# A change to a kernel

A Trainium2 kernel in Tile. Each change is traced through the code before it is run; then its result is given, and at the end why.

## The inputs

From the reference program:

~~~python
D_MODEL = 1024
BATCH = 1
SEQ = 512
DEPTH = 2
CHUNK = 64
N_EVEN = (DEPTH + 1) // 2
N_ODD = DEPTH // 2
D_FF = 2816
DEEPNORM_ALPHA = (2 * DEPTH) ** 0.25
DEEPNORM_BETA = (8 * DEPTH) ** -0.25
LN_EPS = 1e-5
NEG_INF = -1e30
ATT_HEAD_DIM = 64
ATT_WIDTH = 3 * D_MODEL // 4
ATT_HEADS = ATT_WIDTH // ATT_HEAD_DIM
N_PREV_CHUNKS = 8
N_BAND = N_PREV_CHUNKS + 1
REL_CLIP = 128
SSM_WIDTH = D_MODEL - ATT_WIDTH
SSM_GROUP = 16
SSM_GROUPS = SSM_WIDTH // SSM_GROUP
SSM_STATE = 64
DT_MIN = 1e-3
DT_MAX = 1e-1
POOL_WINDOWS = (2, 4, 8, 16)
POOL_WIDTH = D_MODEL // 2
POOL_GROUP = POOL_WIDTH // len(POOL_WINDOWS)
SGU_WIDTH = D_MODEL - POOL_WIDTH
SGU_CHUNK = 128
SGU_HEADS = 4
SGU_HEAD_DIM = SGU_WIDTH // SGU_HEADS
AB_IN = 3 * ATT_WIDTH + SSM_WIDTH
CD_IN = POOL_WIDTH + 2 * SGU_WIDTH
kernel_name = 'hybrid_chunk_causal_encoder'
_first_inputs = setup_inputs
_narrow_inputs = setup_inputs
~~~

The reference program's inputs, by name, type and shape:

~~~text
x: float32 [1, 512, 1024]
ln_g: float32 [2, 3, 1024]
ln_b: float32 [2, 3, 1024]
ffn_w_gate: float32 [2, 2, 1024, 2816]
ffn_w_up: float32 [2, 2, 1024, 2816]
ffn_w_down: float32 [2, 2, 2816, 1024]
ab_w_in: float32 [1, 1024, 2560]
ab_w_out: float32 [1, 1024, 1024]
att_rel_bias: float32 [1, 12, 257]
ssm_a_re: float32 [1, 16, 64]
ssm_a_im: float32 [1, 16, 64]
ssm_log_dt: float32 [1, 16]
ssm_b_re: float32 [1, 16, 64, 16]
ssm_b_im: float32 [1, 16, 64, 16]
ssm_c_re: float32 [1, 16, 16, 64]
ssm_c_im: float32 [1, 16, 16, 64]
ssm_d: float32 [1, 256]
ssm_w_glu: float32 [1, 256, 256]
ssm_b_glu: float32 [1, 256]
cd_w_in: float32 [1, 1024, 1536]
cd_w_out: float32 [1, 1024, 1024]
pool_w: float32 [1, 4, 128, 128]
pool_scale: float32 [1, 512]
sgu_ln_g: float32 [1, 512]
sgu_ln_b: float32 [1, 512]
sgu_w_s: float32 [1, 4, 128, 128]
sgu_b_s: float32 [1, 4, 128]
~~~

## The kernel

This version passes the check below. Parts that the changes do not touch are left out, as marked.

~~~python
import math
from contextlib import contextmanager
from functools import partial
import concourse.bass as bass
import concourse.tile as tile
from concourse import mybir
from concourse.masks import make_identity
from concourse._compat import with_exitstack
F32 = mybir.dt.float32
F32R = mybir.dt.float32r
I32 = mybir.dt.int32
AF = mybir.ActivationFunctionType
ALU = mybir.AluOpType
P = 128
SEQ = 512
D = 1024
NT = SEQ // P
NK = D // P
DFF = 2816
NF = DFF // P
HEADS = 12
NPAIR = HEADS // 2
AW = 768
G = 16
GH = 16
SCH = 8
NC = SEQ // SCH
ALPHA = float(4 ** 0.25)
EPS = 1e-5
RAW = 4
LATE = 3
WARM = 20
NEG = -1e30
GELU_C = math.sqrt(2.0 / math.pi)
QSLOTS = 9
S5STEPS = (0, 4, 2, 1, 1, 1, 1)
NSLOTS = 14
MAGIC = 12582912.0
# ... lines 39 to 44 left out
class Trunk:
    def __init__(self, ctx, tc):
        self.tc = tc
        self.nc = tc.nc
        self.const = ctx.enter_context(tc.tile_pool(name="const", bufs=1))
        self.ident = self.const.tile([P, P], F32, name="ident")
        make_identity(self.nc, self.ident)
        self.cst = self.const.tile([P, 2], F32, name="cst")
        self.nc.gpsimd.memset(self.cst[:, 0:1], -0.5)
        self.nc.gpsimd.memset(self.cst[:, 1:2], -1.0 / D)
        self.xp = ctx.enter_context(tc.tile_pool(name="xp", bufs=1))
        self.xh = self.xp.tile([P, NK, SEQ], F32R, name="xh")
        self.xl = self.xp.tile([P, NK, SEQ], F32R, name="xl")
        self.w = ctx.enter_context(tc.tile_pool(name="w", bufs=5))
        self.sm = ctx.enter_context(tc.tile_pool(name="sm", bufs=4))
        self.ps = ctx.enter_context(tc.tile_pool(name="psum", bufs=8, space=bass.MemoryType.PSUM))
        self.pending, self.mid = [], []
        self.got, self.coming = [], []
        self.dram = ctx.enter_context(tc.tile_pool(name="dram", bufs=1, space=bass.MemoryType.DRAM))
    @contextmanager
    def as_written(self, *engines, after=()):
        ins = self.nc.cur_bb.bb.instructions
        last = ins[-1]
        yield
        start = next(k for k in reversed(range(len(ins))) if ins[k] is last) + 1
        info = mybir.DependencyInfo(mybir.DependencyClass.NoSync, mybir.DependencyReason.DATA)
        for e in engines:
            todo = [i for i in after if i.engine == e] + [i for i in ins[start:] if i.engine == e]
            for a, b in zip(todo, todo[1:]):
                self.tc.add_manual_dep(b, a.name, info, reason="as_written")
    def bank(self):
        return self.ps.tile([P, 512], F32, tag="ps", name="ps")
    def split(self, src, hi, lo, scale=1.0):
        nc = self.nc
        nc.scalar.activation(out=hi, in_=src, func=AF.Copy, scale=scale)
        if isinstance(scale, float) and scale == 1.0:
            nc.vector.tensor_tensor(out=lo, in0=src, in1=hi.bitcast(F32), op=ALU.subtract)
        else:
            nc.vector.scalar_tensor_tensor(out=lo, in0=src, scalar=scale, in1=hi.bitcast(F32),
                                           op0=ALU.mult, op1=ALU.subtract)
    def load(self, ap, shape):
        if self.got:
            return self.got.pop(0)
        return self.halves(self.fetch(ap, shape), shape)
    def fetch(self, ap, shape):
        raw = self.w.tile([P] + shape, F32, tag="raw", name="raw", bufs=RAW)
        self.nc.sync.dma_start(raw, ap)
        return raw
    def hi_lo(self, shape):
        return [self.w.tile([P] + shape, F32R, tag=n, name=n) for n in ("whi", "wlo")]
    def halves(self, raw, shape):
        hi, lo = self.hi_lo(shape)
        self.split(raw, hi, lo)
        return hi, lo
    def load_next(self):
        if self.coming:
            self.got, got = [], self.got
            got.append(self.load(*self.coming.pop(0)))
            self.got = got
    def mm3(self, ps, ah, al, bh, bl, start, stop, onto=False):
        mm = partial(self.nc.tensor.matmul, skip_group_check=onto)
        mm(ps, ah, bh, start=start, stop=False)
        mm(ps, ah, bl, start=False, stop=False)
        mm(ps, al, bh, start=False, stop=stop)
    def to_xt(self, t, src, hs=(0, 1)):
        for h in hs:
            p = self.bank()
            for j in range(4):
                k = 4 * h + j
                self.nc.tensor.transpose(p[:, j * P:(j + 1) * P], src[:, k * P:(k + 1) * P], self.ident)
            pv = p.rearrange("p (j c) -> p j c", j=4)
            self.split(pv, self.xh[:, 4 * h:4 * h + 4, t * P:(t + 1) * P],
                       self.xl[:, 4 * h:4 * h + 4, t * P:(t + 1) * P])
    def rstd(self, var, scale, eps):
        nc = self.nc
        v = self.sm.tile([P, 2], F32, name="rs")
        nc.gpsimd.tensor_scalar(out=v[:, 0:1], in0=var, scalar1=scale, scalar2=eps, op0=ALU.mult, op1=ALU.add)
        nc.gpsimd.tensor_tensor(out=v[:, 1:2], in0=v[:, 0:1], in1=self.cst[:, 0:1], op=ALU.pow)
        return v[:, 1:2]
    def ln_params(self, g_ap, b_ap, pool=None, tag=None):
        if pool:
            gb = pool.tile([P, 2, D], F32, tag=tag, name="lngb")
            g, b = gb[:, 0], gb[:, 1]
        else:
            g, b = (self.w.tile([P, D], F32, tag="raw", name=n, bufs=RAW) for n in ("lng", "lnb"))
        self.nc.sync.dma_start(g, g_ap.partition_broadcast(P))
        self.nc.sync.dma_start(b, b_ap.partition_broadcast(P))
        return g, b
    def ln_tile(self, t, z, p0, p1, yscale, g, b, out=None, spill=None, keep=False):
        s = self.sm.tile([P, 6], F32, name="st")
        for h, p in enumerate((p0, p1)):
            self.add_to(z[:, h * 512:(h + 1) * 512], p, yscale, s[:, h:h + 1])
        self.ln_rest(t, z, s, (p0, p1), g, b, out, spill, keep)
    def add_to(self, zz, p, scale, total=None):
        self.nc.vector.scalar_tensor_tensor(out=zz, in0=p, scalar=scale, in1=zz, op0=ALU.mult, op1=ALU.add,
                                            **({} if total is None else {"accum_out": total}))
    def ln_rest(self, t, z, s, junk, g, b, out=None, spill=None, keep=False):
# ... lines 142 to 148 left out
        n = self.w.tile([P, D], F32, tag="zf", name="zf", bufs=2)
# ... lines 150 to 159 left out
        def finish():
            self.to_xt(t, n)
            to = n if spill is not None and not keep else z
            nc.scalar.activation(out=to, in_=n, func=AF.Copy, scale=ALPHA)
            if spill is not None:
                nc.sync.dma_start(spill[t], to)
        self.pending.append(finish)
    def flush(self, keep=0):
        while len(self.pending) > keep:
            self.pending.pop(0)()
    def cols(self, bks, stat, a=0, b=SEQ):
        for k in range(NK):
            if k == NK // 2 and self.mid:
                self.mid.pop()()
            for bk, f in bks:
                hi, lo = stat(k, f)
                self.mm3(bk[:, a:b], hi, lo, self.xh[:, k, a:b], self.xl[:, k, a:b], k == 0, k == NK - 1)
    def load_x(self, x, xt):
        w, sync = self.coming, self.nc.sync.dma_start
        def ask(t, h):
            c = slice(512 * h, 512 * h + 512)
            sync(xt[t][:, c], x[t * P:(t + 1) * P, c])
        raw = []
# ... lines 183 to 196 left out
        last = [next(i for i in reversed(ins) if i.engine == e) for e in order]
# ... lines 198 to 204 left out
        for i in [i for i in ins[n:] if i.engine == mybir.EngineType.SP]:
            self.tc.add_manual_dep(i, half.name, info, reason="load_x")
        got = list(self.got)
        def rest():
            with self.as_written(*order, after=last):
                self.split(raw[1], *got[1])
                for t in range(2):
                    self.to_xt(t, xt[t], (1,))
                for i in (2, 3):
                    self.split(raw[i], *got[i])
        self.mid = [rest]
        for t in range(2, NT):
            self.pending.append(lambda t=t: self.to_xt(t, xt[t]))
    def gated(self, fg, wg, wu, keep=1):
        bk, jobs = {}, []
        for m, W in enumerate((wg, wu)):
            Wv = W.rearrange("(k p) f -> p k f", p=P)
            for f in range(2):
                bk[m, f] = self.bank()
            wt = [self.load(Wv[:, kh * 4:kh * 4 + 4, fg * 256:fg * 256 + 256], [4, 256]) for kh in range(2)]
            jobs.append(([(bk[m, f], f) for f in range(2)],
                         lambda k, f, wt=wt: [w[:, k % 4, f * P:f * P + P] for w in wt[k // 4]]))
            if not self.pending:
                self.cols(*jobs.pop())
        if jobs:
            self.cols(*jobs[0], 0, 256)
            self.flush(keep)
            self.mid = [self.flush] if self.pending else []
            self.cols(*jobs[1], 0, 256)
            for m in range(2):
                self.cols(*jobs[m], 256, SEQ)
        return bk
    def plain(self, bk, at, tiles):
        for f in range(2):
            th = at.tile([P, SEQ], F32, name="th")
            self.nc.scalar.activation(out=th, in_=bk[0, f], func=AF.Silu)
            self.nc.vector.tensor_tensor(out=th, in0=th, in1=bk[1, f], op=ALU.mult)
            self.split(th.rearrange("p (a c) -> p a c", a=2), *tiles[f])
    def quarters(self, bk, at, hb):
        for f in range(2):
            th = at.tile([P, SEQ], F32, name="th")
            self.nc.scalar.activation(out=th, in_=bk[0, f], func=AF.Silu)
            self.nc.vector.tensor_tensor(out=hb[:, 1 - f::2], in0=th.rearrange("p (a c) -> p a c", a=2),
                                         in1=bk[1, f].rearrange("p (a c) -> p a c", a=2), op=ALU.mult)
    def blocks(self, hb, sl):
        tt = self.nc.vector.tensor_tensor
        self.split(hb[:, 0:3], sl[:, 0:3], sl[:, 7:10])
        tt(out=hb[:, 2], in0=hb[:, 3], in1=hb[:, 2], op=ALU.subtract)
        tt(out=hb[:, 3], in0=hb[:, 1], in1=hb[:, 3], op=ALU.subtract)
        tt(out=hb[:, 1], in0=hb[:, 2], in1=hb[:, 1], op=ALU.subtract)
        tt(out=hb[:, 0], in0=hb[:, 0], in1=hb[:, 1], op=ALU.add)
        self.split(hb, sl[:, 3:7], sl[:, 10:14])
    def token_sums(self, pool, scratch):
        tt = self.nc.vector.tensor_tensor
        A, B, C = (scratch[:, i * 1024:(i + 1) * 1024].rearrange("p (k c) -> p k c", k=4) for i in range(3))
        tq = [pool.tile([P, 2, 4, 256], F32R, tag=f"t{i}", name=f"t{i}") for i in range(4)]
        def whole(out, i, j):
            q = [x[:, 4 * i:4 * i + 4, 256 * j:256 * j + 256].bitcast(F32) for x in (self.xh, self.xl)]
            tt(out=out, in0=q[0], in1=q[1], op=ALU.add)
        def minus(out, a, b):
            tt(out=out, in0=a, in1=b, op=ALU.subtract)
        def keep(i, src):
            self.split(src, tq[i][:, 0], tq[i][:, 1])
        yield tq
        whole(B, 0, 1)
        whole(A, 0, 0)
        minus(A, B, A)
        keep(0, A)
        whole(C, 1, 1)
        minus(B, C, B)
        yield
        keep(2, B)
        minus(C, C, A)
        keep(1, C)
        whole(A, 1, 0)
        minus(A, C, A)
        keep(3, A)
        yield
    def gated7(self, fg, wg, wu, tq, at, hb, tile):
        tt, act = self.nc.vector.tensor_tensor, self.nc.scalar.activation
        shape = [4, 256]
        X, Y, V, Z = (self.bank() for _ in range(4))
        a11, a12, a21, a22 = (self.fetch(W.rearrange("(k p) f -> p k f", p=P)[:, 4 * kh:4 * kh + 4, fg * 256:fg * 256 + 256],
                                         shape) for W in (wg, wu) for kh in range(2))
        def xq(i, j):
            return [x[:, 4 * i:4 * i + 4, 256 * j:256 * j + 256] for x in (self.xh, self.xl)]
        def part(bk, w, b, start=True):
            for r in range(2):
                for k in range(4):
                    c = slice((1 - r) * P, (2 - r) * P)
                    self.mm3(bk[:, r * 256:r * 256 + 256], w[0][:, k, c], w[1][:, k, c], b[0][:, k], b[1][:, k],
                             start and r == k == 0, k == 3, True)
# ... lines 297 to 302 left out
        g = [at.tile([P, SEQ], F32, name="th") for _ in range(2)]
# ... lines 304 to 325 left out
        def two(x):
            return x.rearrange("p (r c) -> p r c", r=2)
# ... lines 328 to 331 left out
    def seven(self, js, slots, xt, wd, tile):
        nc = self.nc
        tt = nc.vector.tensor_tensor
        wv = wd.rearrange("(j two p) d -> two p j d", two=2, p=P)
        b11, b12, b21, b22 = (wv[i][:, :, c:c + 512] for i in range(2) for c in (0, 512))
        units = [js[i:i + 2] for i in range(0, len(js), 2)]
        Y, Z, X, V = ([self.bank() for _ in range(2)] for _ in range(4))
        def part(b, banks, u, w, start, stop, onto=False):
            hi, lo = w
            for i, j in enumerate(u):
                for t in range(2):
                    c = slice(t * P, t * P + P)
                    self.mm3(banks[t], slots[j][:, b, c], slots[j][:, 7 + b, c], hi[:, i], lo[:, i],
                             start and i == 0, stop and i == len(u) - 1, onto)
        def take(banks, half, col, scale):
            for t in range(2):
                self.add_to(xt[2 * half + t][:, col * 512:col * 512 + 512], banks[t], scale)
        held = []
        for u in units:
            shape, rows = [len(u), 512], slice(u[0], u[-1] + 1)
            at_end = u is units[0], u is units[-1]
            w11, w12 = (tile(n, shape) for n in ("b11", "b12"))
            w21 = self.fetch(b21[:, rows], shape)
            p2 = self.halves(w21, shape)
            nc.sync.dma_start(w11, b11[:, rows])
            p1 = self.halves(w11, shape)
            nc.sync.dma_start(w12, b12[:, rows])
            w22 = self.fetch(b22[:, rows], shape)
            t1 = self.w.tile([P] + shape, F32, tag="raw", name="raw", bufs=RAW)
            tt(out=t1, in0=w11, in1=w12, op=ALU.add)
            tt(out=w12, in0=w12, in1=w22, op=ALU.add)
            tt(out=w11, in0=w11, in1=w12, op=ALU.add)
            tt(out=w21, in0=w21, in1=w11, op=ALU.add)
            q4 = self.halves(w21, shape)
            q5 = self.halves(t1, shape)
            part(0, Y, u, p2, *at_end)
            part(2, Z, u, q4, *at_end)
            part(1, X, u, p1, *at_end)
            part(5, V, u, q5, *at_end)
            held.append((u, shape, rows, w11, w12))
        take(Y, 0, 0, 0.5)
        take(Z, 1, 0, 0.5)
        take(X, 0, 0, 0.5)
        take(V, 1, 1, 0.5)
        for u, shape, rows, w11, w12 in held:
            part(4, X, u, self.halves(w11, shape), False, u is units[-1], True)
        take(X, 0, 1, -0.5)
        for u, shape, rows, w11, w12 in held:
            part(3, V, u, self.load(b22[:, rows], shape), False, u is units[-1], True)
        take(V, 0, 1, 0.5)
        for u, shape, rows, w11, w12 in held:
            part(6, X, u, self.halves(w12, shape), False, u is units[-1], True)
        take(X, 1, 1, -0.5)
        take(X, 1, 0, 0.5)
    def usual(self, Fs, act, wd, res, each, keep=None):
        bk = [[self.bank() for _ in range(2)] for _ in range(NT)]
        def part(F, t, hi, lo, hs=(0, 1)):
            for h in hs:
                c = slice(t % 2 * P, t % 2 * P + P)
                self.mm3(bk[t][h], act[F][0][:, t // 2, c], act[F][1][:, t // 2, c],
                         hi[:, h * 512:h * 512 + 512], lo[:, h * 512:h * 512 + 512], F == Fs[0], F == Fs[-1])
        for F in Fs[:-res]:
            hi, lo = self.load(wd[F * P:F * P + P], [D])
            for t in range(NT):
                part(F, t, hi, lo)
        kept = [(keep or self.load)(wd[F * P:F * P + P], [D]) for F in Fs[-res:]]
        each = each()
        next(each)
        for t in range(NT):
            for h in range(2):
                for r in range(res):
                    part(Fs[-res + r], t, *kept[r], hs=(h,))
                self.flush(1)
            each.send((t, bk[t]))
    def ffn1(self, wg, wu, wd, g_ap, b_ap, spill, fetch, side, cut=5, n7=3, res=4):
        nc, tc = self.nc, self.tc
        n0 = NF // 2 - n7
        with tc.tile_pool(name="act", bufs=1, reuse_waits="tile") as ap, \
                tc.tile_pool(name="at", bufs=2, reuse_waits="tile") as at:
            def tiles(pool, f):
                a = pool.tile([P, 2, 2, SEQ // 2], F32R, name=f"act{f}")
                return a[:, 0], a[:, 1]
            last = {f: tiles(ap, f) for f in range(2 * cut, 2 * n0)}
            with self.as_written(mybir.EngineType.PE):
                with tc.tile_pool(name="act0", bufs=1, reuse_waits="tile") as a0:
                    act = {f: tiles(a0, f) for f in range(2 * cut)}
                    act.update(last)
                    steps = iter(())
                    for fg in range(n0):
                        if fg == 1:
                            steps = side([a0.tile([P, 2048], F32R if i == LATE - 1 else F32, name=f"side{i}")
                                          for i in range(LATE)])
                        if fg:
                            for _ in zip(range(S5STEPS[fg - 1]), steps):
                                pass
                        self.plain(self.gated(fg, wg, wu, 0), at, [act[2 * fg], act[2 * fg + 1]])
                    for _ in steps:
                        pass
                    xt = fetch()
                    def add():
                        t, p = yield
                        while True:
                            for h in range(2):
                                self.add_to(xt[t][:, h * 512:h * 512 + 512], p[h], 0.5)
                            t, p = yield
                    self.usual(range(2 * cut), act, wd, res, add)
                with tc.tile_pool(name="act7", bufs=1, reuse_waits="tile") as a7:
                    slots = {}
                    for fg in range(n0, n0 + n7):
                        slots[fg] = a7.tile([P, 14, 256], F32R, name=f"sl{fg}")
                        hb = a7.tile([P, 4, 256], F32, tag="hb", name="hb")
                        self.quarters(self.gated(fg, wg, wu), at, hb)
                        self.blocks(hb, slots[fg])
                    self.seven(list(range(n0, n0 + n7)), slots, xt, wd,
                               lambda n, shape: a7.tile([P] + shape, F32, tag=f"{n}_{shape[0]}", name=n))
            Fs = range(2 * cut, 2 * n0)
            def norm():
                g, b = self.ln_params(g_ap, b_ap)
                t, p = yield
                while True:
                    if t >= NT - 2:
                        self.load_next()
                    self.ln_tile(t, xt[t], *p, 0.5, g, b, None, spill, True)
                    t, p = yield
            self.usual(Fs, last, wd, res, norm)
    def ffn7(self, xt, wg, wu, wd, g_ap, b_ap, out=None, fetch=None, groups=(3, 3, 3), res=4, sevens=(2, 3, 5, 6, 8, 9, 10)):
        first = [sum(groups[:i]) for i in range(len(groups) + 1)]
        n7 = first[-1]
        with self.tc.tile_pool(name="act", bufs=1, reuse_waits="tile") as ap, \
                self.tc.tile_pool(name="at", bufs=2, reuse_waits="tile") as at:
            slots, act = {}, {}
            def held(n, shape):
                return ap.tile([P] + shape, F32, tag=f"{n}_{math.prod(shape)}", name=n)
            def slot():
                return ap.tile([P, 14, 256], F32R, tag="sl", name="sl", bufs=max(groups))
            with self.as_written(mybir.EngineType.PE):
                scratch = slot().bitcast(F32).rearrange("p a c -> p (a c)")
                sums = self.token_sums(ap, scratch)
                tq = next(sums)
                for fg in range(NF // 2):
                    by7, hb = fg in sevens, None
                    if by7 or fg < n7:
                        hb = at.tile([P, 4, 256], F32, tag="hb", name="hb", bufs=1)
                    if by7:
                        self.gated7(fg, wg, wu, tq, at, hb, held)
                    else:
                        bk = self.gated(fg, wg, wu)
                        if fg < n7:
                            self.quarters(bk, at, hb)
                    sl = slot()
                    if fg < n7:
                        slots[fg] = sl
                        self.blocks(hb, sl)
                    else:
                        for f in range(2):
                            act[2 * fg + f] = [sl[:, 4 * f + 2 * i:4 * f + 2 * i + 2] for i in range(2)]
                        if by7:
                            for f in range(2):
                                self.split(hb[:, 1 - f::2], *act[2 * fg + f])
                        else:
                            self.plain(bk, at, [act[2 * fg], act[2 * fg + 1]])
                    if fg < 2:
                        next(sums)
                    if fg == 0 and fetch is not None:
                        xt = fetch()
                    if fg + 1 in first:
                        self.seven(list(range(first[first.index(fg + 1) - 1], fg + 1)), slots, xt, wd, held)
            n = [0]
            def keep(rows, shape):
                n[0] += 1
                if n[0] % 2 == 0:
                    return self.load(rows, shape)
                w = ap.tile([P, 2] + shape, F32R, tag=f"t{n[0]}", name="kept")
                w = [w[:, i] for i in range(2)]
                self.split(self.fetch(rows, shape), *w)
                return w
            def norm():
                g, b = self.ln_params(g_ap, b_ap, ap, "t0")
                t, p = yield
                while True:
                    if t < NT - 1:
                        self.load_next()
                    self.ln_tile(t, xt[t], *p, 0.5, g, b, None if out is None else out[t * P:(t + 1) * P])
                    t, p = yield
            self.usual(range(2 * n7, NF), act, wd, res, norm, keep)
    def out_proj(self, W, stat, order, get_z, g_ap, b_ap, spill=None):
        Wv = W.rearrange("(c p) d -> p c d", p=P)
        groups = [order[i:i + 2] for i in range(0, 8, 2)]
        res = {}
        ba = []
        def part(bk, t, c, h, hi, lo, i):
            sh, sl = stat[c]
            self.mm3(bk, sh[:, t * P:t * P + P], sl[:, t * P:t * P + P], hi, lo, i == 0, i == 7)
        def fetch(grp, h):
            raw = Wv[:, grp[0]:grp[1] + 1, h * 512:h * 512 + 512]
            return self.load(raw, [2, 512])
        nxt = fetch(groups[0], 0)
        yield
        for gi, grp in enumerate(groups):
            hi, lo = nxt
            if gi == 0:
                ba += [self.bank() for _ in range(NT)]
            for i, c in enumerate(grp):
                for t in range(NT):
                    part(ba[t], t, c, 0, hi[:, i], lo[:, i], gi * 2 + i)
                    if i == 1 and t == 0 and gi < 3:
                        nxt = fetch(groups[gi + 1], 0)
                    yield
        kept = [fetch(grp, 1) for grp in groups]
        g, b = self.ln_params(g_ap, b_ap)
        for t in range(NT):
            bb = self.bank()
            for gi, grp in enumerate(groups):
                hi, lo = kept[gi]
                for i, c in enumerate(grp):
                    part(bb, t, c, 1, hi[:, i], lo[:, i], gi * 2 + i)
                if gi == 1:
                    self.flush(1)
            if t >= NT - 2:
                self.load_next()
            self.ln_tile(t, get_z(t), ba[t], bb, 1.0, g, b, None, spill)
    def gelu2(self, y, out, tmp):
        nc = self.nc
        nc.scalar.activation(out=tmp, in_=y, func=AF.Square)
        nc.vector.tensor_scalar(out=tmp, in0=tmp, scalar1=0.044715, scalar2=1.0, op0=ALU.mult, op1=ALU.add)
        nc.vector.tensor_tensor(out=tmp, in0=tmp, in1=y, op=ALU.mult)
        nc.scalar.activation(out=tmp, in_=tmp, func=AF.Tanh, scale=GELU_C)
        nc.vector.scalar_tensor_tensor(out=out, in0=tmp, scalar=1.0, in1=y, op0=ALU.add, op1=ALU.mult)
# ... lines 560 to 574 left out
    def s5_prepare(self, pk_ap, slots):
        nc = self.nc
        c = self.const
        self.mag8 = c.tile([P, G], F32, name="mag8")
        self.bg = c.tile([P, 2], F32, name="bglu")
        self.s5d = {n: self.dram.tile([P, G * P], F32, name="s5" + n) for n in ("bh", "bl", "ch", "cl", "th", "tl")}
        self.s5r = [self.dram.tile([P, G * NC], F32, name=f"s5r{i}") for i in range(2)]
        self.us_d = self.dram.tile([SEQ, G * GH], F32, name="us_d")
        tt, ts, stt = nc.vector.tensor_tensor, nc.vector.tensor_scalar, nc.vector.scalar_tensor_tensor
        free = [[t, 0] for t in slots[:-1]]
        def take(*shape):
            n = math.prod(shape)
            for f in free:
                if f[1] + n <= 2048:
                    v = f[0][:, f[1]:f[1] + n]
                    f[1] += n
                    names = "abc"[:len(shape)]
                    return v if len(shape) == 1 else v.rearrange(
                        f"p ({' '.join(names)}) -> p {' '.join(names)}", **dict(zip(names, shape)))
            raise ValueError("no room")
        pk = take(3 * G + 4 * G * GH + G + 2)
        nc.sync.dma_start(pk, pk_ap)
        are, aim, ldt = (pk[:, i * G:(i + 1) * G] for i in range(3))
# ... lines 598 to 605 left out
        def unit(cn, sn):
            tt(out=t1, in0=cn, in1=cn, op=ALU.mult)
            tt(out=t2, in0=sn, in1=sn, op=ALU.mult)
            tt(out=t1, in0=t1, in1=t2, op=ALU.add)
            ts(out=t1, in0=t1, scalar1=-0.5, scalar2=1.5, op0=ALU.mult, op1=ALU.add)
            tt(out=cn, in0=cn, in1=t1, op=ALU.mult)
            tt(out=sn, in0=sn, in1=t1, op=ALU.mult)
# ... lines 613 to 627 left out
        def horner(out, coefs):
            ts(out=out, in0=x2, scalar1=coefs[0], scalar2=None, op0=ALU.mult)
            for cf in coefs[1:]:
                stt(out=out, in0=out, scalar=cf, in1=x2, op0=ALU.add, op1=ALU.mult)
# ... lines 632 to 641 left out
        PR = take(G, SCH + 1)
        PI = take(G, SCH + 1)
# ... lines 644 to 649 left out
        def double(R, I, lo, n, a, b):
            r0, i0 = R[:, :, lo:lo + n], I[:, :, lo:lo + n]
            k = lo + n - 1
            rn = R[:, :, k:k + 1].to_broadcast([P, R.shape[1], n])
            im = I[:, :, k:k + 1].to_broadcast([P, R.shape[1], n])
            a, b = a[:, :, 0:n], b[:, :, 0:n]
            tt(out=a, in0=r0, in1=rn, op=ALU.mult)
            tt(out=b, in0=i0, in1=im, op=ALU.mult)
            tt(out=R[:, :, lo + n:lo + 2 * n], in0=a, in1=b, op=ALU.subtract)
            tt(out=a, in0=r0, in1=im, op=ALU.mult)
            tt(out=b, in0=i0, in1=rn, op=ALU.mult)
            tt(out=I[:, :, lo + n:lo + 2 * n], in0=a, in1=b, op=ALU.add)
        for n in (1, 2, 4):
            double(PR, PI, 1, n, u, w)
        RR = take(G, SCH)
        RI = take(G, SCH)
# ... lines 666 to 686 left out
        V = take(G, GH)
        W = take(G, GH)
        X = take(G, GH)
# ... lines 690 to 708 left out
        for _ in range(3):
# ... lines 710 to 724 left out
        yield
        def keep(src, name, gc):
            i = nkeep[0] % 2
            nkeep[0] += 1
            h, l = (slots[-1][:, (2 * i + x) * 512:(2 * i + x + 1) * 512].rearrange("p (g n) -> p g n", g=4) for x in range(2))
            sh4 = [P, 4, P] if len(src.shape) == 3 else None
            hv, lv = (h, l) if sh4 else (x.rearrange("p g (t h) -> p g t h", h=GH) for x in (h, l))
            self.split(src, hv, lv)
            for x, nm in ((h, name + "h"), (l, name + "l")):
                nc.sync.dma_start(self.s5d[nm][:, gc * 512:(gc + 1) * 512],
                                  x.bitcast(F32).rearrange("p g n -> p (g n)"))
        for gc in range(4):
            gs = slice(4 * gc, 4 * gc + 4)
            def bc(x, y, n):
                return x[:, gs].unsqueeze(2).to_broadcast([P, 4, n, GH]), \
                    y[:, gs].unsqueeze(3).to_broadcast([P, 4, n, GH])
# ... lines 741 to 763 left out
    def mix_ab(self, W, Wout, rel, wglu, g_ap, b_ap, xspill, spill):
# ... lines 765 to 767 left out
        with tc.tile_pool(name="m1", bufs=1, reuse_waits="tile") as m1, \
                tc.tile_pool(name="m2", bufs=2, reuse_waits="tile") as m2:
            strips = []
            for i in range(2):
                s = m1.tile([P, 512], F32, name=f"strip{i}")
# ... lines 773 to 776 left out
            def ask(name, c0, n):
                weights[name] = [self.load(Wv[:, k:k + 1024 // n, c0:c0 + n], [1024 // n, n])
                                 for k in range(0, NK, 1024 // n)]
            def ask_qk(w, p):
                ask("qk"[w] + str(p), w * AW + p * P, P)
            def ask_v(r):
                ask(f"v{r}", 2 * AW + r * 256, 256)
            vt = {}
            def values(r, tiles):
                if 2 * r not in vt:
                    for p in (2 * r, 2 * r + 1):
                        vt[p] = m1.tile([P, NT, 4, 64], F32R, tag="vy", name=f"v{p}", bufs=6)
# ... lines 789 to 801 left out
            def qk(p, out):
                for nm, sc in (("q", -0.125), ("k", 1.0)):
# ... lines 804 to 809 left out
                    h = m2.tile([P, SEQ], F32R, tag=nm + "h", name=nm + "h")
                    l = m2.tile([P, SEQ], F32R, tag=nm + "l", name=nm + "l")
# ... lines 812 to 815 left out
            def ask_rp(p):
                weights["rp"] = m1.tile([P, 2, 256], F32, tag="rp", name="rp")
                nc.sync.dma_start(weights["rp"], rel[:, 2 * p:2 * p + 2])
            def strip(n):
                s, rp = strips[n % 2], weights["rp"][:, n % 2]
                ts(out=s[:, 256:448], in0=rp[:, 0:192], scalar1=rp[:, 0:1], scalar2=-1.0,
                   op0=ALU.subtract, op1=ALU.mult)
                ts(out=s[64:128, 448:512], in0=rp[64:128, 192:256], scalar1=rp[64:128, 0:1], scalar2=-1.0,
                   op0=ALU.subtract, op1=ALU.mult)
            def scores(p, q_h, q_l, k_h, k_l, pr):
                pr += [m2.tile([P, 1280], F32, tag="pr", name="pr") for _ in range(2)]
                sums = [self.sm.tile([P, 4], F32, name="sums") for _ in range(2)]
                mx = [self.sm.tile([P, 4], F32, name="mx") for _ in range(2)]
# ... lines 829 to 864 left out
            def weigh(n, pr):
                p, h = n // 2, n % 2
                if h == 0:
                    yf[0] = m1.tile([P, SEQ], F32, tag="yf", name="yf")
                tmp = m1.tile([P, SEQ], F32, tag="ytmp", name="ytmp")
                pv = self.bank()
                wait = []
                def product(parts, ph, pl):
                    for j, o, w in parts:
                        va = vt[p][:, j, 2 * h:2 * h + 2].rearrange("p a d -> p (a d)")
                        nc.tensor.matmul(pv[:, j * P:], va, ph[:, o:o + w], start=j == 0, stop=False)
                        nc.tensor.matmul(pv[:, j * P:], va, pl[:, o:o + w], start=False, stop=j == NT - 1)
                for parts in (((0, 0, 512),), ((1, 0, 384),), ((2, 0, 256), (3, 256, 128))):
                    if len(wait) == 2:
                        product(*wait.pop(0))
                    bk = self.bank()
# ... lines 881 to 885 left out
                    ph = m2.tile([P, SEQ], F32R, tag="ph", name="ph")
                    pl = m2.tile([P, SEQ], F32R, tag="pl", name="pl")
# ... lines 888 to 896 left out
                if h == 1:
                    y = m1.tile([P, 2, SEQ], F32R, tag="vy", name=f"y{p}", bufs=6)
# ... lines 899 to 901 left out
            def s5_in(tiles):
                hl = weights["us"]
                for t in tiles:
                    bk = self.bank()
                    for k in range(NK):
                        hi, lo = hl[k // 4]
                        self.mm3(bk[:, 0:256], self.xh[:, k, t * P:t * P + P], self.xl[:, k, t * P:t * P + P],
                                 hi[:, k % 4], lo[:, k % 4], k == 0, k == NK - 1)
                    ut = m1.tile([P, 256], F32, tag="tg", name="ut", bufs=2)
                    nc.scalar.activation(out=ut, in_=bk[:, 0:256], func=AF.Copy)
                    nc.sync.dma_start(self.us_d[t * P:(t + 1) * P], ut)
            def s5_u(uh, ul):
                zt = self.w.tile([P, SCH, P], F32, tag="zf", name="zt", bufs=2)
                z = m1.tile([P, 8, SCH, GH], F32, tag="sz", name="sz")
# ... lines 916 to 930 left out
            def s5_s():
                sh = m1.tile([P, G, NC], F32R, tag="ssh", name="ssh")
                sl = m1.tile([P, G, NC], F32R, tag="ssl", name="ssl")
                for x in (sh, sl):
                    nc.gpsimd.memset(x.bitcast(F32)[:, :, 0:1], 0.0)
                return sh, sl
            def mats(name, gc, tags=None):
                out = []
                for i, x in enumerate("hl"):
                    if tags:
                        t = m1.tile([P, 4, P], F32R, tag=tags[i], name="st" + x)
                    else:
                        t = m2.tile([P, 4, P], F32R, tag="st" + x, name="st" + x)
                    nc.sync.dma_start(t.bitcast(F32).rearrange("p g n -> p (g n)"),
                                      self.s5d[name + x][:, gc * 512:(gc + 1) * 512])
                    out.append(t)
                return out
            def s5_state(j, uh, ul, sh, sl):
                gs = slice(8 * j, 8 * j + 8)
                rc = m1.tile([P, 512], F32, tag="rc", name="rc")
                rs = m1.tile([P, 512], F32, tag="rs", name="rs")
# ... lines 952 to 963 left out
                a, b, c = (m1.tile([P, 512], F32, tag="t" + x, name="t" + x) for x in "abc")
                yield
                top, bot = slice(0, 64), slice(64, 128)
                def rotate(src, out, tmp, op):
                    tt(out=out, in0=src, in1=rc, op=ALU.mult)
                    yield
                    tt(out=tmp[top], in0=src[bot], in1=rs[bot], op=ALU.mult)
                    yield
                    tt(out=tmp[bot], in0=src[top], in1=rs[top], op=ALU.mult)
                    yield
                    tt(out=out, in0=out, in1=tmp, op=op)
# ... lines 975 to 987 left out
            def ask_out(q, j):
                out_mats.append((mats("t", 2 * j + q), mats("c", 2 * j + q, (("ta", "tb"), ("rc", "rs"))[j])))
            def s5_out(q, uh, ul, sh, sl, z):
                y = m1.tile([P, 512], F32, tag="tg", name="y5", bufs=2)
                t = m1.tile([P, 512], F32, tag="tc", name="t5")
# ... lines 993 to 1008 left out
            def s5_turn(z, gth, banks):
                for q in range(2):
                    bk = self.bank()
                    for t in range(4):
                        nc.tensor.transpose(bk[:, t * P:(t + 1) * P], z[:, 4 * q + t], self.ident)
                    src = bk.rearrange("p (t j c) -> p t j c", j=2, c=NC)
                    banks.append(src)
                    views = [x.rearrange("p j (c t) -> p t j c", t=SCH)[:, 4 * q:4 * q + 4] for x in gth]
                    self.split(src, *views)
                    yield
            def s5_glu(gh, gl, banks):
                hi, lo = weights["glu"]
                yh = m1.tile([P, 2, SEQ], F32R, tag="ssh", name="ybh")
                yl = m1.tile([P, 2, SEQ], F32R, tag="ssl", name="ybl")
                for j in range(2):
# ... lines 1024 to 1029 left out
                    th = m1.tile([P, 512], F32, tag="tg", name="th5", bufs=2)
# ... lines 1031 to 1039 left out
            def every(g):
                for _ in g:
                    pass
# ... lines 1043 to 1055 left out
            u = [m1.tile([P, G, NC], F32R, tag=t, name=t) for t in ("uh", "ul")]
# ... lines 1057 to 1067 left out
            def get_z(t):
                z = m2.tile([P, D], F32, tag="pr", name="z")
                nc.sync.dma_start(z, xspill[t])
                return z
            proj = self.out_proj(Wout, stat, [0, 1, 2, 3, 6, 7, 4, 5], get_z, g_ap, b_ap, spill)
            ss, ys, gth, banks, glu = [], [], [], [], []
            def others(p):
# ... lines 1075 to 1082 left out
                if p == 2:
                    ys.append(m1.tile([P, SCH, P], F32, tag="sz", name="sz"))
# ... lines 1085 to 1089 left out
                if p == 4:
                    yield from values(2, (2, 3))
                    gth.extend(m1.tile([P, 2, SEQ], F32R, tag=t, name="g" + t) for t in ("uh", "ul"))
# ... lines 1093 to 1109 left out
            def ask_glu():
                weights["glu"] = self.load(wglu.rearrange("(k p) f -> p k f", p=P), [2, 256])
# ... lines 1112 to 1146 left out
    def mix_cd(self, W, Wout, pool_w, pool_s, ln2, wsT, b_s, xt, g_ap, b_ap):
# ... lines 1148 to 1150 left out
        PAD = 16
        with tc.tile_pool(name="n1", bufs=1, reuse_waits="tile") as n1, \
                tc.tile_pool(name="n2", bufs=2, reuse_waits="tile") as n2:
# ... lines 1154 to 1162 left out
            lgb = n1.tile([P, 2, 512], F32, name="lgb")
            nc.sync.dma_start(lgb, ln2.partition_broadcast(P))
            bsb = n1.tile([P, 4, P], F32, name="bsb")
            nc.sync.dma_start(bsb, b_s.partition_broadcast(P))
            psc = n1.tile([P, 4], F32, name="psc")
            nc.sync.dma_start(psc, pool_s)
            wsr = n1.tile([P, 4, P], F32, name="wsr")
# ... lines 1170 to 1172 left out
            wsh = n1.tile([P, 4, P], F32R, name="wsh")
            wsl = n1.tile([P, 4, P], F32R, name="wsl")
            self.split(wsr, wsh, wsl)
            pwr = n1.tile([P, 4, P], F32, name="pwr")
            nc.sync.dma_start(pwr, pool_w.rearrange("g c d -> c g d"))
            pwh = n1.tile([P, 4, P], F32R, name="pwh")
            pwl = n1.tile([P, 4, P], F32R, name="pwl")
            self.split(pwr, pwh, pwl)
            inv = n1.tile([P, PAD], F32, name="inv")
            for i in range(PAD):
                nc.gpsimd.memset(inv[:, i:i + 1], 1.0 / (i + 1))
            pad = [n1.tile([P, PAD + SEQ], F32, name=f"pad{i}") for i in range(3)]
            for x in pad:
                nc.gpsimd.memset(x[:, 0:PAD], 0.0)
            vh = [n1.tile([P, 512], F32R, name=f"vh{t}") for t in range(NT)]
            vl = [n1.tile([P, 512], F32R, name=f"vl{t}") for t in range(NT)]
            for t in range(NT):
                v = n2.tile([P, 512], F32, tag="v", name="v")
                tmp = n2.tile([P, 512], F32, tag="vt", name="vt")
                self.gelu2(bks[t], v, tmp)
                st = self.sm.tile([P, 6], F32, name="st1")
                mv = self.sm.tile([P, 2], F32, name="mv")
# ... lines 1195 to 1201 left out
            def cols(c0):
                hi, lo = self.load(Wv[:, :, c0:c0 + P], [NK, P])
                bk = self.bank()
                for k in range(NK):
                    self.mm3(bk, hi[:, k], lo[:, k], self.xh[:, k], self.xl[:, k], k == 0, k == NK - 1)
                return bk
            pooled, ug = {}, {}
            def pool_in(g, bk):
# ... lines 1210 to 1218 left out
                m = n2.tile([P, SEQ], F32, tag="pm", name="pm")
# ... lines 1220 to 1223 left out
                mh = n2.tile([P, SEQ], F32R, tag="mh", name="mh")
                ml = n2.tile([P, SEQ], F32R, tag="ml", name="ml")
                self.split(m, mh, ml)
                pooled[g] = (mh, ml)
            def result(i, src, scale):
                yh = n1.tile([P, SEQ], F32R, name=f"yh{i}")
                yl = n1.tile([P, SEQ], F32R, name=f"yl{i}")
                self.split(src, yh, yl, scale)
                stat.append((yh, yl))
            def pool_out(g):
                bk = self.bank()
                self.mm3(bk, pwh[:, g], pwl[:, g], *pooled[g], True, True)
                result(g, bk, psc[:, g:g + 1])
            def gate_in(h, bk):
                u = n2.tile([P, SEQ], F32, tag="v", name="u")
                tmp = n2.tile([P, SEQ], F32, tag="vt", name="vt")
                self.gelu2(bk, u, tmp)
                ug[h] = u
            def gate_out(h):
                sv = self.bank()
                for n in range(NT):
                    self.mm3(sv[:, n * P:(n + 1) * P], vh[n][:, h * P:(h + 1) * P], vl[n][:, h * P:(h + 1) * P],
                             wsh[:, h], wsl[:, h], True, True)
                svv = sv.rearrange("p (n t) -> p n t", n=NT)
                s = n2.tile([P, NT, P], F32, tag="pm", name="s")
                tt(out=s, in0=svv, in1=bsb[:, h].unsqueeze(1).to_broadcast([P, NT, P]), op=ALU.add)
                sf = s.rearrange("p n t -> p (n t)")
                tt(out=sf, in0=sf, in1=ug[h], op=ALU.mult)
                result(4 + h, sf, 0.5)
# ... lines 1253 to 1271 left out
def kernel_body(ctx, tc, x, ln_g, ln_b, wg, wu, wd, ab_in, ab_out, rel, s5pk, w_glu,
                      cd_in, cd_out, pool_w, pool_s, sgu_ln, wsT, b_s, out):
    k = Trunk(ctx, tc)
    s0 = [k.dram.tile([P, D], F32, name=f"s0_{t}") for t in range(NT)]
    s1 = [k.dram.tile([P, D], F32, name=f"s1_{t}") for t in range(NT)]
    def first(*Ws):
        k.coming = []
        for W, c0, n in Ws:
            Wv, w = W.rearrange("(k p) f -> p k f", p=P), 1024 // n
            k.coming += [(Wv[:, i * w:i * w + w, c0:c0 + n], [w, n]) for i in range(8 // w)]
    with tc.tile_pool(name="xa", bufs=1, reuse_waits="tile") as xa:
        def x_tiles():
            pairs = [xa.tile([P, 2, D], F32, tag=f"x{i}", name=f"x{i}") for i in range(2)]
            return [pairs[t // 2][:, t % 2] for t in range(NT)]
        def x_again():
            xt = x_tiles()
            for t in range(NT):
                tc.nc.sync.dma_start(xt[t], x[t * P:(t + 1) * P])
                tc.nc.scalar.activation(out=xt[t], in_=xt[t], func=AF.Copy, scale=ALPHA)
            return xt
        def side(slots):
            return k.s5_prepare(s5pk, [xa.tile([P, 2048], F32, tag=f"x{i}", name=f"xs{i}") for i in range(2)] + slots)
# ... lines 1294 to 1299 left out
    with tc.tile_pool(name="xb", bufs=1, reuse_waits="tile") as xb:
        xt = [xb.tile([P, D], F32, name=f"xb{t}") for t in range(NT)]
        def x_back():
            for t in range(NT):
                tc.nc.sync.dma_start(xt[t], s1[t])
            return xt
        first((wg[1, 0], 0, 256), (wu[1, 0], 0, 256))
        k.ffn7(xt, wg[0, 1], wu[0, 1], wd[0, 1], ln_g[0, 2], ln_b[0, 2], fetch=x_back)
# ... lines 1308 to 1311 left out
        k.ffn7(xt, wg[1, 1], wu[1, 1], wd[1, 1], ln_g[1, 2], ln_b[1, 2], out=out)
def _layout(i):
    import numpy as np
    idx = np.clip(128 + np.arange(P)[:, None] - np.arange(256)[None, :], -128, 128) + 128
    are, aim = (np.tile(i[n][0].T, (2, 1)) for n in ("ssm_a_re", "ssm_a_im"))
    ldt = np.tile(i["ssm_log_dt"][0][None, :], (P, 1))
    br, bi = (i[n][0].transpose(1, 0, 2).reshape(64, -1) for n in ("ssm_b_re", "ssm_b_im"))
    cr, ci = (i[n][0].transpose(2, 0, 1).reshape(64, -1) for n in ("ssm_c_re", "ssm_c_im"))
    dcol = np.tile(i["ssm_d"][0].reshape(G, GH).T, (SCH, 1))
# ... lines 1321 to 1334 left out
def kernel(**inputs):
# ... lines 1336 to 1342 left out
    for name, a in _layout({n: _np.asarray(v) for n, v in inputs.items()}).items():
        a = _np.ascontiguousarray(a)
        arrays[f"in_{name}_dram"] = a
        args.append(nc.dram_tensor(f"in_{name}_dram", a.shape, _mybir.dt.from_np(a.dtype), kind="ExternalInput").ap())
    args.append(nc.dram_tensor("out_0_dram", (SEQ, D), _mybir.dt.float32, kind="ExternalOutput").ap())
# ... lines 1348 to 1352 left out
~~~

## The check

Each version is built for the chip and then run in the instruction-level simulator with its race detector on. The run must end, and the outputs must be finite and agree with the reference within bounds. A version can fail by a data race, a semaphore race, a deadlock, NaN or inf, wrong values, a read of memory that it has not written, or a refusal by the build. The simulator fills memory that was never written with NaN and refuses most reads of bytes that still belong to an earlier tile. Tile gives a tile its slot at its first write; tiles of one tag take their slots in the order in which the code first writes them, while other ready work may be reordered; a deadlock over slots is found when the kernel is built. The race detector takes semaphore waits and drains, with what follows from them, as order. Queue order serves between TensorE's matmuls and transposes, except in the row-tile case below; on another engine it does not order a compute instruction's write after an earlier compute instruction's read, whatever the distance. It also counts as data races, when nothing orders them, two engines on one PSUM bank and 32-partition quadrant, reads included; two matmuls from different row tiles of one tiling mode into one bank and quadrant; and two Pool instructions in which different Q7 cores both read or both write the same 16 partitions, the cores being counted from each operand's start partition. A wait on an engine's compute instruction covers its earlier compute instructions. Most reads of SBUF or PSUM bytes last written under another tensor's name are refused, padding included.

## Change 1, to the kernel above

~~~diff
--- before.py
+++ after.py
@@ -33,7 +33,7 @@
 NEG = -1e30
 GELU_C = math.sqrt(2.0 / math.pi)
 QSLOTS = 9
-S5STEPS = (0, 4, 2, 1, 1, 1, 1)
+S5STEPS = (0, 4, 2, 1)
 NSLOTS = 14
 MAGIC = 12582912.0
 LOG2E = 1.4426950408889634
@@ -383,7 +383,7 @@
             part(6, X, u, self.halves(w12, shape), False, u is units[-1], True)
         take(X, 1, 1, -0.5)
         take(X, 1, 0, 0.5)
-    def usual(self, Fs, act, wd, res, each, keep=None):
+    def usual(self, Fs, act, wd, res, each, keep=None, beside=None):
         bk = [[self.bank() for _ in range(2)] for _ in range(NT)]
         def part(F, t, hi, lo, hs=(0, 1)):
             for h in hs:
@@ -394,6 +394,8 @@
             hi, lo = self.load(wd[F * P:F * P + P], [D])
             for t in range(NT):
                 part(F, t, hi, lo)
+            if beside:
+                beside(F)
         kept = [(keep or self.load)(wd[F * P:F * P + P], [D]) for F in Fs[-res:]]
         each = each()
         next(each)
@@ -403,59 +405,39 @@
                     part(Fs[-res + r], t, *kept[r], hs=(h,))
                 self.flush(1)
             each.send((t, bk[t]))
-    def ffn1(self, wg, wu, wd, g_ap, b_ap, spill, fetch, side, cut=5, n7=3, res=4):
-        nc, tc = self.nc, self.tc
-        n0 = NF // 2 - n7
-        with tc.tile_pool(name="act", bufs=1, reuse_waits="tile") as ap, \
-                tc.tile_pool(name="at", bufs=2, reuse_waits="tile") as at:
-            def tiles(pool, f):
-                a = pool.tile([P, 2, 2, SEQ // 2], F32R, name=f"act{f}")
-                return a[:, 0], a[:, 1]
-            last = {f: tiles(ap, f) for f in range(2 * cut, 2 * n0)}
+    def ffn1(self, wg, wu, wd, g_ap, b_ap, spill, fetch, side, cut=5, res=4):
+        tc = self.tc
+        with tc.tile_pool(name="at0", bufs=2, reuse_waits="tile") as at, \
+                tc.tile_pool(name="act0", bufs=1, reuse_waits="tile") as a0:
+            act = {}
+            for f in range(2 * cut):
+                a = a0.tile([P, 2, 2, SEQ // 2], F32R, name=f"act{f}")
+                act[f] = a[:, 0], a[:, 1]
+            steps = iter(())
             with self.as_written(mybir.EngineType.PE):
-                with tc.tile_pool(name="act0", bufs=1, reuse_waits="tile") as a0:
-                    act = {f: tiles(a0, f) for f in range(2 * cut)}
-                    act.update(last)
-                    steps = iter(())
-                    for fg in range(n0):
-                        if fg == 1:
-                            steps = side([a0.tile([P, 2048], F32R if i == LATE - 1 else F32, name=f"side{i}")
-                                          for i in range(LATE)])
-                        if fg:
-                            for _ in zip(range(S5STEPS[fg - 1]), steps):
-                                pass
-                        self.plain(self.gated(fg, wg, wu, 0), at, [act[2 * fg], act[2 * fg + 1]])
-                    for _ in steps:
-                        pass
-                    xt = fetch()
-                    def add():
+                for fg in range(cut):
+                    if fg == 1:
+                        steps = side([a0.tile([P, 2048], F32R if i == LATE - 1 else F32, name=f"side{i}")
+                                      for i in range(LATE)])
+                    if fg:
+                        for _ in zip(range(S5STEPS[fg - 1]), steps):
+                            pass
+                    self.plain(self.gated(fg, wg, wu, 0), at, [act[2 * fg], act[2 * fg + 1]])
+                xt = []
+                def add():
+                    t, p = yield
+                    while True:
+                        for h in range(2):
+                            self.add_to(xt[t][:, h * 512:h * 512 + 512], p[h], 0.5)
                         t, p = yield
-                        while True:
-                            for h in range(2):
-                                self.add_to(xt[t][:, h * 512:h * 512 + 512], p[h], 0.5)
-                            t, p = yield
-                    self.usual(range(2 * cut), act, wd, res, add)
-                with tc.tile_pool(name="act7", bufs=1, reuse_waits="tile") as a7:
-                    slots = {}
-                    for fg in range(n0, n0 + n7):
-                        slots[fg] = a7.tile([P, 14, 256], F32R, name=f"sl{fg}")
-                        hb = a7.tile([P, 4, 256], F32, tag="hb", name="hb")
-                        self.quarters(self.gated(fg, wg, wu), at, hb)
-                        self.blocks(hb, slots[fg])
-                    self.seven(list(range(n0, n0 + n7)), slots, xt, wd,
-                               lambda n, shape: a7.tile([P] + shape, F32, tag=f"{n}_{shape[0]}", name=n))
-            Fs = range(2 * cut, 2 * n0)
-            def norm():
-                g, b = self.ln_params(g_ap, b_ap)
-                t, p = yield
-                while True:
-                    if t >= NT - 2:
-                        self.load_next()
-                    self.ln_tile(t, xt[t], *p, 0.5, g, b, None, spill, True)
-                    t, p = yield
-            self.usual(Fs, last, wd, res, norm)
-    def ffn7(self, xt, wg, wu, wd, g_ap, b_ap, out=None, fetch=None, groups=(3, 3, 3), res=4, sevens=(2, 3, 5, 6, 8, 9, 10)):
-        first = [sum(groups[:i]) for i in range(len(groups) + 1)]
+                def beside(i):
+                    if next(steps, 0) == 0 and not xt:
+                        xt.extend(fetch())
+                self.usual(range(2 * cut), act, wd, res, add, beside=beside)
+        self.ffn7(xt, wg, wu, wd, g_ap, b_ap, groups=(3,), res=res, sevens=(8, 9, 10), lo=cut, spill=spill)
+    def ffn7(self, xt, wg, wu, wd, g_ap, b_ap, out=None, fetch=None, groups=(3, 3, 3), res=4, sevens=(3, 5, 6, 8, 9),
+             lo=0, spill=None):
+        first = [lo + sum(groups[:i]) for i in range(len(groups) + 1)]
         n7 = first[-1]
         with self.tc.tile_pool(name="act", bufs=1, reuse_waits="tile") as ap, \
                 self.tc.tile_pool(name="at", bufs=2, reuse_waits="tile") as at:
@@ -468,7 +450,7 @@
                 scratch = slot().bitcast(F32).rearrange("p a c -> p (a c)")
                 sums = self.token_sums(ap, scratch)
                 tq = next(sums)
-                for fg in range(NF // 2):
+                for fg in range(lo, NF // 2):
                     by7, hb = fg in sevens, None
                     if by7 or fg < n7:
                         hb = at.tile([P, 4, 256], F32, tag="hb", name="hb", bufs=1)
@@ -490,11 +472,11 @@
                                 self.split(hb[:, 1 - f::2], *act[2 * fg + f])
                         else:
                             self.plain(bk, at, [act[2 * fg], act[2 * fg + 1]])
-                    if fg < 2:
+                    if fg - lo < 2:
                         next(sums)
-                    if fg == 0 and fetch is not None:
+                    if fg == lo and fetch is not None:
                         xt = fetch()
-                    if fg + 1 in first:
+                    if fg + 1 in first[1:]:
                         self.seven(list(range(first[first.index(fg + 1) - 1], fg + 1)), slots, xt, wd, held)
             n = [0]
             def keep(rows, shape):
@@ -509,9 +491,9 @@
                 g, b = self.ln_params(g_ap, b_ap, ap, "t0")
                 t, p = yield
                 while True:
-                    if t < NT - 1:
+                    if (NT - 2 <= t if spill else t < NT - 1):
                         self.load_next()
-                    self.ln_tile(t, xt[t], *p, 0.5, g, b, None if out is None else out[t * P:(t + 1) * P])
+                    self.ln_tile(t, xt[t], *p, 0.5, g, b, None if out is None else out[t * P:(t + 1) * P], spill, True)
                     t, p = yield
             self.usual(range(2 * n7, NF), act, wd, res, norm, keep)
     def out_proj(self, W, stat, order, get_z, g_ap, b_ap, spill=None):
~~~

### Trace

1. The hunks, in order.
- `S5STEPS` shrinks from seven entries (sum 10) to `(0, 4, 2, 1)` (sum 7).
- `usual` gains `beside`, called after each streamed `F`.
- `ffn1` is rewritten. Pools `at0`/`act0` hold ten act tiles and three side tiles. The drain `for _ in steps: pass` goes, and the remaining steps and `fetch()` move into `beside`. The rest is handed to `ffn7` with `lo=5`, `groups=(3,)`, `sevens=(8,9,10)` and `spill`.
- `ffn7` gets `lo`, `spill` and new default `sevens=(3,5,6,8,9)`. `first` is offset by `lo`, and the loop starts at `lo`.
- The `next(sums)` and fetch tests become relative to `lo`, and `first[1:]` is used.
- `norm` picks its `load_next` turns by `spill` and passes `spill, True` to `ln_tile`.

2. `S5STEPS` indices. `cut=5`, so `fg` is 1..4 and `S5STEPS[fg - 1]` uses indices 0..3 of four entries. `zip(range(n), steps)` draws from the range first, so it takes exactly n steps: 0, 4, 2, 1. Indexing closes.

3. Is `fetch` reached? `usual(range(10), ..., res=4)` streams `Fs[:-4]`, F=0..5, so `beside` is called six times. A bare `yield` makes `next(steps, 0)` return None, and None == 0 is false. Only exhaustion gives 0, and then `xt.extend(fetch())` runs once. With Y yields in `s5_prepare`, call Y-7+1 must be at most 6, so Y ≤ 12. The old schedule placed 10 steps before its drain, which fits. Some yields lie in omitted lines, so the total is not proved.

4. Slots of `xa`. `x_again` makes tiles of tags `x0`/`x1` after the generator ends, so they follow `xs0`/`xs1` in code order. Each is `[P, 2048]` against `[P, 2, D]`, 8192 bytes both. The DMA waits for the release of the s5 scratch, so no old bytes are read. The dependence to carry forward is that `xt` cannot be written until s5 is wholly finished.

5. PSUM while `beside` runs. `self.ps` has `bufs=8`. `usual` builds `bk` as 4 × 2 banks, and F=0 runs `part(0, t, hi, lo)` for t=0..3 and both h. Eight tiles of tag `ps` are therefore first written before `beside(0)`. None is released until `each.send((t, bk[t]))`, whose `add_to` reads it after F=6..9 accumulate. Between `beside(0)` and `beside(5)` no bank is free.

6. Does a remaining s5 step need a bank? The passing version ended all steps with `for _ in steps: pass` before `usual`, between gated calls that take four banks each. The printed `yield` stands before `for gc in range(4)`, and the gc body is largely omitted. What is printed: `pk` brings `are, aim, ldt` and B, C with the state on partitions (`_layout` tiles the 64 states twice). `keep` stores matrices named t, c and b, and accepts a three-dimensional `src` of `[P, 4, P]`, beside the four-dimensional `p g t h` one. `mats("t", ...)` loads `[P, 4, P]` beside the c matrices.
A t matrix from token-channel to token-channel contracts over the state, which lies on partitions. The Trainium skill's VectorE page says its lanes have no cross-partition path, so elementwise work cannot form it. TensorE does such a contraction, and the skill's PSUM page says its only output is PSUM. Four groups of 128 fp32 columns are exactly one 512-column bank. A `bank()` in the gc steps is thus strongly indicated, though its line is not printed.

7. Are gc steps still left at `beside`? Seven steps are consumed by fg=4. The old sequence 4, 2, 1, 1, 1, 1 fits six setup steps and four gc steps. Then gc 0 starts at fg=4, and gc 1, 2, 3 start at F=0, 1, 2. If gc had no yield, the final `next` would run the whole loop, again in `beside` unless Y is below 7. The removed drain and the existence of `beside` itself show that leftovers are expected.

8. Following that to its end. The s5 bank would be the ninth live tile of tag `ps` and waits for a `bk` tile. That tile is released by `add_to(xt[t]...)`. `xt[t]` needs `x_again`, which needs the `xs` slots (step 4), which need s5 to finish, which needs the bank. The cycle closes without any engine order. `as_written(PE)` makes it tighter: the s5 matmul must precede `part(1, ...)`, while the release needs F=9.

9. `ffn7` with `lo=5`. `first=[5,8]`, n7=8. fg=5, 6, 7 run `gated` and `blocks`; at fg=7, `fg + 1 = 8` is in `first[1:]` and `seven([5,6,7])` runs. Omitting `first[0]` avoids a false hit only for fg+1=5, which never occurs. `next(sums)` runs at 5 and 6, so all four `tq` exist before `gated7(8)`.

10. Tag `sl`, three buffers. First writes are sl5, scratch, sl6, sl7; sl7 waits for scratch, finished at fg=6. Then sl8, sl9 and sl10 follow sl5, sl6 and sl7 after `seven`, which is earlier in PE order. Three act slots suffice for F=16..21. No cycle here.

11. Tail of that call. `range(16, 22)` with res=4 streams F=16, 17 and keeps 18..21: n=1 and 3 go to `t1` and `t3`, n=2 and 4 use `load`. `lngb` takes `t0`, last read by `gated7(10)`. `load_next` runs at t=2, 3, as in the old `ffn1`. Two kept `whi` plus two loaded fit five buffers.

12. Other `ffn7` calls. fg=2 and fg=10 now use `gated`. At fg=10 `plain` splits into `[P,2,256]` views of `sl`, matching `th` as `a=2`. With `spill=None`, `finish` picks z whether `keep` is True or not; `ln_rest` is partly left out and may read `keep` elsewhere. Space: the `xa` pool and `xb` are both 16384 bytes, so the `ffn7` pools meet the same room, and `act0` shrank.

13. Weighing. The slot, index and shape checks close. The outstanding hazard is step 8: s5 steps that need TensorE run while `usual` holds all eight PSUM banks, and the wait is circular. It would be met on every schedule, when the kernel is built. It rests on an inferred bank allocation in omitted lines, so some chance of passing remains; in that case the riskiest new access would be `x_again` over the `xs` slots, closed by the exhaustion test in `beside`. The forecast is a deadlock over PSUM slots.

Verdict before the run: it deadlocks (chance of passing: 35 in 100).

### Result

The version deadlocked.

~~~text
DeadlockException: Deadlock detected!
Tile x0_1580 (needed by I-1582, InstDMACopy from kernel.py::1271) is waiting for a slot of tag 'x0' (without tag= or offset=, a tile's tag is its name) of pool 'xa' (bufs=1); all of that tag's slots are held by xs0_427.
Tile x1_1581 (needed by I-1586, InstDMACopy from kernel.py::1271) is waiting for a slot of tag 'x1' (without tag= or offset=, a tile's tag is its name) of pool 'xa' (bufs=1); all of that tag's slots are held by xs1_428.
Tile ps_1332 (needed by I-1333, InstMatmult from kernel.py::732) is waiting for a slot of tag 'ps' (without tag= or offset=, a tile's tag is its name) of pool 'psum' (bufs=8); all of that tag's slots are held by ps_1294, ps_1295, ps_1296, ps_1297, ps_1298, ps_1299, ps_1300, ps_1301.
Tile whi_1652 (needed by I-1654, InstActivation from kernel.py::79) is waiting for a slot of tag 'whi' (without tag= or offset=, a tile's tag is its name) of pool 'w' (bufs=5); all of that tag's slots are held by whi_1375, whi_1446, whi_1517, whi_1592, whi_1622.
Tile raw_1794 (needed by I-1795, InstDMACopy from kernel.py::91) is waiting for a slot of tag 'raw' (without tag= or offset=, a tile's tag is its name) of pool 'w' (bufs=4); all of that tag's slots are held by raw_1650, raw_1656, raw_1662, raw_1668.
If the tiles on a line above must be live at the same time, raise bufs= for their tag or give some of them another tag.
  line 1330, in kernel: with _tile.TileContext(nc) as tc:
~~~

## Trying a fix

Step 8 found this fault: `ps_1332` is the s5 bank, `ps_1294` to `ps_1301` are the eight of `usual`, and `xs0_427` and `xs1_428` hold back `x0_1580` and `x1_1581`. S5 must finish before `usual` takes its banks; `beside` can still place `fetch`.

~~~diff
--- before.py
+++ after.py
@@ -424,4 +424,6 @@
                             pass
                     self.plain(self.gated(fg, wg, wu, 0), at, [act[2 * fg], act[2 * fg + 1]])
+                for _ in steps:
+                    pass
                 xt = []
                 def add():
~~~

After `gated(4)` only its four banks are live, and `plain` releases them, so every s5 step can obtain a bank. The generator is then exhausted, `beside(0)` runs `fetch()` once, and `x0` and `x1` wait only for finished s5 scratch. No tile or byte is added. The `whi` and `raw` waits follow from the same cycle and should go. A second fault may remain in the new `ffn7` call, whose `keep=True` reaches left-out lines of `ln_rest`. Chance of passing: 80 in 100.

The patched version passed the check.

The pass confirms that the `whi` and `raw` waits went with the ring and that the left-out `ln_rest` lines stop nothing; the patched version was not run on a chip. The patch cures the fault. It gives up the overlap of the remaining s5 steps with `usual`; `beside` keeps only `fetch`. "S5 must finish before `usual` takes its banks" is too strong: a `usual` that left enough banks free for the s5 steps would also do; how many they hold at once stands in left-out lines.

## Why change 1 failed

The deciding rule is in the message: a tile waits while all slots of its tag are held. If the release of every such slot needs the waiting work to finish, then once the slots are held no order of the remaining instructions can help, so `as_written` on PE only tightens the ring. The earlier kernel had the same eight-bank `usual`, but `for _ in steps: pass` finished s5 before it.

On a chip. The build stops while the instructions are being ordered, so no program exists and nothing reaches a chip.

The trace in hindsight. The forecast before the run was right. Step 8 decided it, building on steps 4 and 5.

Step 12 is false in "`act0` shrank": with `cut=5` it holds ten act tiles and three side tiles in both versions. What left was the six `last` tiles of pool `act`.

Steps 6 and 7 rested on left-out lines and said so. The bank that an InstMatmult waits for settles that an s5 step uses TensorE inside `beside`. The ids make it likely that `fetch()` was reached in the fourth call, which gives Y = 10 and agrees with step 3's limit of 12. Which gc falls at which F stays unproved. In the patched version the question no longer matters, since `beside(0)` finds the generator exhausted.

To carry over. When work that takes PSUM tiles is moved inside a phase that holds every slot of that tag, trace what frees those slots. If the release of every one of them has to wait for the moved work, through a buffer which that work still holds or through a forced instruction order, the build deadlocks.
